# A change to a kernel

A Trainium2 kernel in Tile. Each change is traced through the code before it is run; then its result is given, and at the end why.

## The reference

~~~python
import numpy as np
def setup_inputs():
    batch, dim = 1024, 4096
    return {
        "x": np.random.randn(batch, dim).astype(np.float32),
        "y": np.random.randn(batch, dim).astype(np.float32),
    }
def reference(x: np.ndarray, y: np.ndarray) -> np.ndarray:
    z = x * y
    return (0.5 * z * (1 + np.tanh(np.sqrt(2 / np.pi) * (z + 0.044715 * z ** 3)))).astype(np.float32)
import numpy as _np_drawn
_drawn = setup_inputs
def setup_inputs():
    _np_drawn.random.seed(50398192)
    return _drawn()
~~~

## The kernel

This version passes the check below.

~~~python
from contextlib import ExitStack
import concourse.bass as bass
import concourse.tile as tile
from concourse import bass_utils, mybir
from concourse._compat import with_exitstack
F32 = mybir.dt.float32
GELU = mybir.ActivationFunctionType.Gelu_apprx_tanh
X_LOADS = [(0, 16384), (16384, 32768)]
Y_LOADS = [(0, 16384, 0), (16384, 24576, 0), (24576, 32768, 8192)]
STEP = 4096
STORES = [(0, 16384), (16384, 32768)]
Y_RING = 16384
def _hoist(nc, issued):
    here = nc.cur_bb.bb.instructions
    first = nc.main_func.blocks[0].instructions
    for ins in issued:
        del here[next(k for k, i in enumerate(here) if i is ins or i.name == ins.name)]
    engine = issued[0].engine
    at = next(
        k
        for k, i in enumerate(first)
        if i.engine == engine and type(i).__name__ == "InstDrain"
    )
    first[at:at] = issued
@with_exitstack
def kernel_body(
    ctx: ExitStack,
    tc: tile.TileContext,
    x: bass.AP,
    y: bass.AP,
    out: bass.AP,
):
    nc = tc.nc
    P = nc.NUM_PARTITIONS
    x_r = x.flatten_outer_dims().rearrange("(p a) c -> p (a c)", p=P)
    y_r = y.flatten_outer_dims().rearrange("(p a) c -> p (a c)", p=P)
    out_r = out.flatten_outer_dims().rearrange("(p a) c -> p (a c)", p=P)
    total_f = x_r.shape[1]
    tc.close()
    tc.compile()
    xs = nc.alloc_sbuf_tensor("xs", [P, total_f], F32).ap()
    ys = nc.alloc_sbuf_tensor("ys", [P, Y_RING], F32).ap()
    sem_x = [nc.alloc_semaphore(f"sem_x{i}") for i in range(len(X_LOADS))]
    sem_y = [nc.alloc_semaphore(f"sem_y{i}") for i in range(len(Y_LOADS))]
    sem_o = [nc.alloc_semaphore(f"sem_o{i}") for i in range(len(STORES))]
    sem_w = nc.alloc_semaphore("sem_w")
    sem_mul = nc.alloc_semaphore("sem_mul")
    sem_act = nc.alloc_semaphore("sem_act")
    def load_x(i):
        a, b = X_LOADS[i]
        return nc.sync.dma_start(out=xs[:, a:b], in_=x_r[:, a:b]).then_inc(sem_x[i], 16)
    def load_y(i):
        a, b, r = Y_LOADS[i]
        return nc.sync.dma_start(
            out=ys[:, r : r + b - a], in_=y_r[:, a:b]
        ).then_inc(sem_y[i], 16)
    scratch = nc.dram_tensor("first_write", [16, 128], F32, kind="Internal").ap()
    first = nc.scalar.dma_start(out=scratch[:, :], in_=x_r[:16, :128])
    first.then_inc(sem_w, 16)
    _hoist(nc, [first.ins])
    _hoist(nc, [load_x(0).ins, load_y(0).ins])
    load_x(1)
    for i in (1, 2):
        nc.sync.wait_ge(sem_mul, (Y_LOADS[i][1] - Y_LOADS[1][0]) // STEP)
        load_y(i)
    n = 0
    for i, (a, b, r) in enumerate(Y_LOADS):
        for j, (xa, xb) in enumerate(X_LOADS):
            if xa <= a < xb:
                nc.vector.wait_ge(sem_x[j], 16)
        nc.vector.wait_ge(sem_y[i], 16)
        for c in range(a, b, STEP):
            nc.vector.tensor_mul(
                out=xs[:, c : c + STEP],
                in0=xs[:, c : c + STEP],
                in1=ys[:, r + c - a : r + c - a + STEP],
            ).then_inc(sem_mul, 1)
            n += 1
            nc.scalar.wait_ge(sem_mul, n)
            nc.scalar.activation(
                out=xs[:, c : c + STEP], in_=xs[:, c : c + STEP], func=GELU
            ).then_inc(sem_act, 1)
    for i, (a, b) in enumerate(STORES):
        nc.sync.wait_ge(sem_act, b // STEP)
        nc.sync.dma_start(out=out_r[:, a:b], in_=xs[:, a:b]).then_inc(sem_o[i], 16)
    for i in range(len(STORES)):
        nc.sync.wait_ge(sem_o[i], 16)
    nc.sync.wait_ge(sem_w, 16)
    nums = sorted(s.num for s in [*sem_x, *sem_y, *sem_o, sem_w, sem_mul, sem_act])
    assert nums == list(range(nums[0], nums[-1] + 1))
    nc.sync.sem_clear(range(nums[0], nums[-1] + 1))
_INS = ['x', 'y']
_OUTS = [((1024, 4096), 'float32')]
def kernel(**inputs):
    import numpy as _np
    import concourse.bacc as _bacc
    import concourse.tile as _tile
    from concourse import mybir as _mybir
    from concourse.bass_utils import run_bass_kernel_spmd as _run
    nc = _bacc.Bacc("TRN2", target_bir_lowering=False, num_devices=1)
    arrays, args = {}, []
    for name in _INS:
        a = _np.ascontiguousarray(inputs[name])
        if a.dtype.kind in "iu":
            a = a.astype(_np.int64)
        arrays[f"in_{name}_dram"] = a
        args.append(nc.dram_tensor(f"in_{name}_dram", a.shape, _mybir.dt.from_np(a.dtype), kind="ExternalInput").ap())
    for i, (shape, dtype) in enumerate(_OUTS):
        dt = _mybir.dt.from_np(_np.dtype(dtype))
        args.append(nc.dram_tensor(f"out_{i}_dram", shape, dt, kind="ExternalOutput").ap())
    with _tile.TileContext(nc) as tc:
        kernel_body(tc, *args)
    r = _run(nc, [arrays], core_ids=[0])
    got = tuple(r.results[0][f"out_{i}_dram"] for i in range(len(_OUTS)))
    return got[0]
~~~

## The check

Each version is built for the chip and then run in the instruction-level simulator with its race detector on. The run must end, and the outputs must be finite and agree with the reference within bounds. A version can fail by a data race, a semaphore race, a deadlock, NaN or inf, wrong values, a read of memory that it has not written, or a refusal by the build. The simulator fills memory that was never written with NaN and refuses most reads of bytes that still belong to an earlier tile. Tile gives a tile its slot at its first write; tiles of one tag take their slots in the order in which the code first writes them, while other ready work may be reordered; a deadlock over slots is found when the kernel is built.

## Change 1, to the kernel above

~~~diff
--- before.py
+++ after.py
@@ -40,6 +40,7 @@
     tc.compile()
     xs = nc.alloc_sbuf_tensor("xs", [P, total_f], F32).ap()
     ys = nc.alloc_sbuf_tensor("ys", [P, Y_RING], F32).ap()
+    ws = nc.alloc_sbuf_tensor("ws", [P, 128], F32).ap()
     sem_x = [nc.alloc_semaphore(f"sem_x{i}") for i in range(len(X_LOADS))]
     sem_y = [nc.alloc_semaphore(f"sem_y{i}") for i in range(len(Y_LOADS))]
     sem_o = [nc.alloc_semaphore(f"sem_o{i}") for i in range(len(STORES))]
@@ -55,15 +56,18 @@
             out=ys[:, r : r + b - a], in_=y_r[:, a:b]
         ).then_inc(sem_y[i], 16)
     scratch = nc.dram_tensor("first_write", [16, 128], F32, kind="Internal").ap()
-    first = nc.scalar.dma_start(out=scratch[:, :], in_=x_r[:16, :128])
+    fill = nc.vector.memset(ws[:16, :], 0.0).then_inc(sem_mul, 1)
+    ready = nc.scalar.wait_ge(sem_mul, 1)
+    first = nc.scalar.dma_start(out=scratch[:, :], in_=ws[:16, :])
     first.then_inc(sem_w, 16)
-    _hoist(nc, [first.ins])
+    _hoist(nc, [fill.ins])
+    _hoist(nc, [ready.ins, first.ins])
     _hoist(nc, [load_x(0).ins, load_y(0).ins])
     load_x(1)
     for i in (1, 2):
-        nc.sync.wait_ge(sem_mul, (Y_LOADS[i][1] - Y_LOADS[1][0]) // STEP)
+        nc.sync.wait_ge(sem_mul, 1 + (Y_LOADS[i][1] - Y_LOADS[1][0]) // STEP)
         load_y(i)
-    n = 0
+    n = 1
     for i, (a, b, r) in enumerate(Y_LOADS):
         for j, (xa, xb) in enumerate(X_LOADS):
             if xa <= a < xb:
~~~

### Trace

1. The hunks in order.
   - Hunk 1 adds `ws`, an SBUF tensor `[128, 128]` F32, 512 bytes per partition.
   - Hunk 2 adds `fill`, a Vector memset of `ws[:16, :]` that increments `sem_mul` by 1; adds `ready`, a Scalar wait on `sem_mul >= 1`; changes the source of `first` from `x_r` to `ws`; hoists `fill` on Vector and `ready, first` on Scalar; adds 1 to the Sync thresholds for y loads 1 and 2; and starts `n` at 1.

2. Space. `xs` is 32768 × 4 = 131072 bytes per partition and `ys` is 16384 × 4 = 65536, together 196608. With `ws` the sum is 197120. The Trainium skill's SBUF page gives about 208 KiB usable, so about 15,700 bytes remain. It fits.

3. Operand legality. `memset(ws[:16, :], 0.0)` is a Vector write of SBUF starting at partition 0. `first` copies SBUF `[16, 128]` to a DRAM tensor `[16, 128]` from the Activation queue, F32 on both sides, with no cast. Shapes agree: 16 × 128 elements each.

4. What does `_hoist` do with each list? It deletes each instruction from the current block by identity or name, takes `issued[0].engine`, finds that engine's first `InstDrain` in block 0, and inserts the list before it. For `[fill.ins]` the engine is Vector. For `[ready.ins, first.ins]` it is Activation, and the slice insertion keeps wait before DMA. `ready` must be an object with `.ins`: `wait_ge` is called in the old code only as a statement, while `memset(...).then_inc` mirrors `load_x`, whose `then_inc` result is used with `.ins`. Whether `wait_ge` returns such a handle is not printed; an engine instruction builder normally does, and nothing shown contradicts it.

5. Does the hoisted wait stall the start? Scalar's `ready` stands before Scalar's drain in block 0, and Vector's `fill` stands before Vector's drain. `fill` waits on nothing, so it finishes and raises `sem_mul` to 1 before Vector joins any barrier that follows. Scalar then passes, issues `first` and reaches its drain. No cycle exists. Sync's hoisted loads are independent of both.

6. Is `ws` ordered from memset to DMA? The write completes, the increment fires on completion of the memset, and Scalar's wait precedes the DMA on the same sequencer. The skill's DMA page says semaphore waits occur on the issuing sequencer before dispatch. Only partitions 0–15 are written, and exactly those are read. Closed by `ready = nc.scalar.wait_ge(sem_mul, 1)`.

7. Can another increment meet `ready`'s threshold of 1? All later `sem_mul` increments come from Vector multiplies, behind `fill` in Vector's stream. A multiply could pass only after `fill` was issued; Vector is a strict FIFO, and its increments fire on completion in that order. So value 1 comes from `fill` alone.

8. Multiply counts. Load 0 gives chunks at 0, 4096, 8192, 12288; load 1 gives 16384 and 20480; load 2 gives 24576 and 28672. Total 8 multiplies, so `sem_mul` runs 1 to 9.
   - First trip: `n` becomes 2, and Scalar waits for 2, which is `fill` plus multiply 1.
   - Fifth trip: `n` is 6, fill plus five.
   - Last: `n` is 9, final value 9. Each activation waits for its own multiply.

9. Sync thresholds. `Y_LOADS[1][0]` is 16384. For i=1: (24576 − 16384)/4096 = 2, plus 1 is 3, so multiplies 1 and 2 are done; they read `ys[0:8192]`, the bytes load 1 overwrites. For i=2: 4 + 1 = 5, so multiplies 3 and 4 are done; they read `ys[8192:16384]`, which load 2 overwrites. The offset covers both; without it load 1 would race multiply 2.

10. Do stores still wait rightly? `sem_act` is untouched by `fill`: thresholds 16384/4096 = 4 and 8 match eight activations in order. Output ranges cover 0 to 32768.

11. Is the clear at the end ordered after every wait and increment? Sync waits for both `sem_o`, the second of which follows `sem_act` 8, which follows Scalar's wait for 9. Vector's waits on `sem_x` and `sem_y` precede its last multiply. `ready` precedes `first` on Scalar, and `wait_ge(sem_w, 16)` follows `first`. The increment by `fill` lies before the multiplies. No semaphore was added, so `nums` stays contiguous.

12. Could initial semaphore state matter, with `sem_mul` incremented before the block-0 barrier? Nothing printed clears it there; the closing clear comes after all uses. `sem_x[0]` and `sem_w` are likewise incremented by hoisted work, though that alone proves nothing for Vector's drain position. `_hoist` requires a Vector `InstDrain` in block 0; the preamble itself is not printed.

13. Weighing. The riskiest new access is the DMA read of `ws`, closed by `ready` on `fill`'s increment; the riskiest count is the Sync reuse of `ys`, closed by the added 1. What remains is the unseen handle of `wait_ge` and the unseen preamble. The forecast is a pass.

Verdict before the run: it passes the check (chance of passing: 82 in 100).

### Result

The version passed the check. It also gave the right result on a Trainium2 chip.

## Why change 1 passed

A near version read memory that it had not written, or went out of bounds:

~~~text
RuntimeError: Attempt to read data for sbuf tensor ws (id: 8) accessed memory that's uninitialized
~~~

From that version to this one:

~~~diff
--- before.py
+++ after.py
@@ -57,13 +57,16 @@
         ).then_inc(sem_y[i], 16)
     scratch = nc.dram_tensor("first_write", [16, 128], F32, kind="Internal").ap()
+    fill = nc.vector.memset(ws[:16, :], 0.0).then_inc(sem_mul, 1)
+    ready = nc.scalar.wait_ge(sem_mul, 1)
     first = nc.scalar.dma_start(out=scratch[:, :], in_=ws[:16, :])
     first.then_inc(sem_w, 16)
-    _hoist(nc, [first.ins])
+    _hoist(nc, [fill.ins])
+    _hoist(nc, [ready.ins, first.ins])
     _hoist(nc, [load_x(0).ins, load_y(0).ins])
     load_x(1)
     for i in (1, 2):
-        nc.sync.wait_ge(sem_mul, (Y_LOADS[i][1] - Y_LOADS[1][0]) // STEP)
+        nc.sync.wait_ge(sem_mul, 1 + (Y_LOADS[i][1] - Y_LOADS[1][0]) // STEP)
         load_y(i)
-    n = 0
+    n = 1
     for i, (a, b, r) in enumerate(Y_LOADS):
         for j, (xa, xb) in enumerate(X_LOADS):
~~~

The riskiest access is the read of `ws` by `first = nc.scalar.dma_start(out=scratch[:, :], in_=ws[:16, :])`. Its bytes come only from `fill = nc.vector.memset(ws[:16, :], 0.0).then_inc(sem_mul, 1)`, on the same 16 partitions and all 128 columns. `ready = nc.scalar.wait_ge(sem_mul, 1)` orders the two, and `_hoist(nc, [ready.ins, first.ins])` keeps the wait ahead of the DMA. The rule comes from the code and the skill pages: an increment attached to an engine instruction fires on its completion, and a DMA's wait is made by the issuing sequencer before dispatch.

The extra increment is carried everywhere `sem_mul` is counted. Sync's thresholds become 3 and 5, so multiplies 1 and 2, then 3 and 4, are done before their parts of `ys` are overwritten. `n = 1` makes Scalar wait for 2 up to 9.

The near version has the same DMA from `ws` but no `fill` and no `ready`. Its message names `ws` as read while uninitialized; the only printed reader there is `first`. The differing lines supply the write, its order and the shifted counts. A version with `fill` but the old counts is not run.

The trace in hindsight. The forecast was right. Step 6 decided it, by matching the written partitions 0 to 15 to those read and closing the order with `ready`. Steps 8 and 9 close the shifted counts. Recounted: 197120 bytes per partition with about 15,700 left, eight multiplies, final value 9, thresholds 3 and 5. Step 4 rested on a guess that `wait_ge` returns an object with `.ins`, and step 12 left the unprinted preamble open, including the Vector `InstDrain` and the early increment of `sem_mul`. The build, the simulator pass and the right result on the chip settle that neither breaks this version.

To carry over. When a hoisted DMA is moved to a new SBUF source, check that a write of exactly those bytes is hoisted too and waited on before the DMA. When that write increments a shared counting semaphore, recount every other wait on it.
